# A change to a kernel

A Trainium2 kernel in raw Bass. Each change is traced through the code before it is run; then its result is given, and at the end why.

## The inputs

From the reference program:

~~~python
D_MODEL = 1024
BATCH = 1
SEQ = 512
DEPTH = 2
CTX_LEN = 256
GRID_W = 64
BLOCK = 128
WINDOW = 128
ROPE_BASE = 10000.0
EPS = 1e-6
NEG_INF = -1e30
H_A = 8
HKV_A = 2
G_A = H_A // HKV_A
HD_A = 64
SCALE_A = HD_A ** -0.5
H_B = 8
Q_LORA = 384
KV_LORA = 256
NOPE_B = 64
ROPE_B = 32
V_B = 64
SCALE_B = (NOPE_B + ROPE_B) ** -0.5
W_C = 512
CONV_K = 3
W_BRANCH = 512
IN_SIZES = (H_A * HD_A, HKV_A * HD_A, HKV_A * HD_A, W_BRANCH,
            Q_LORA, KV_LORA, ROPE_B, W_BRANCH,
            W_C, W_C, W_C, W_BRANCH,
            D_MODEL, D_MODEL, D_MODEL)
D_IN = sum(IN_SIZES)
HEAD_DIM = 64
Q_BLOCK = 128
NEG_BIG = -1e30
F_MIN = 1e-6
A_HEADS = 6
A_KV_HEADS = 2
ROPE_THETA = 10000.0
B_HEADS = 4
B_KEY_DIM = 64
B_CHUNK = 64
C_HEADS = 6
C_KV_HEADS = 2
C_BRANCHES = ((128, 1), (512, 4), (2048, 16))
D_FF = 2816
CONV_W = 3
A_W = A_HEADS * HEAD_DIM
B_W = B_HEADS * HEAD_DIM
B_K = B_HEADS * B_KEY_DIM
C_W = C_HEADS * HEAD_DIM
MIX_W = A_W + B_W + C_W
IN_W = sum(SPLITS)
def setup_inputs(seed=0):
    out = dict(first_inputs(seed))
    for name, value in second_inputs(seed + 1).items():
        if name != "x":
            out[name + "_2"] = value
    return out
def setup_inputs(seed=0):
    import zlib
    import numpy as np
    out = dict(_drawn_inputs(seed))
    spreads = {}
    factors = {'sink': 8.0,
     'g_qa': 8.0,
     'g_kva': 8.0,
     'b_ada_2': 2.681,
     'norm_g_2': 4.975,
     'a_q_norm_2': 8.0,
     'a_k_norm_2': 8.0,
     'b_out_norm_2': 8.0,
     'c_q_norm_2': 8.0,
     'c_k_norm_2': 8.0,
     'conv_b_2': 7.842}
    for name, (base, spread) in spreads.items():
        noise = np.random.default_rng([zlib.crc32(name.encode()), seed]).standard_normal(out[name].shape)
        drawn = base * np.exp(spread * noise) if base else spread * noise
        out[name] = jnp.asarray(drawn.astype(out[name].dtype))
    for name, factor in factors.items():
        out[name] = (out[name] * factor).astype(out[name].dtype)
    return out
~~~

## The kernel

This version passes the check below. Parts that the changes do not touch are left out, as marked.

~~~python
import numpy as np
import concourse.bass as bass
from concourse import mybir
from contextlib import ExitStack
F32 = mybir.dt.float32
F32R = mybir.dt.float32r
I32 = mybir.dt.int32
ALU = mybir.AluOpType
ACT = mybir.ActivationFunctionType
AX = mybir.AxisListType
P = 128
DM = 1024
KD = DM // P
SEQ = 512
CTX = 256
NT = SEQ + CTX
NXB = SEQ // P
NTB = NT // P
# ... lines 19 to 21 left out
NEG = -1e30
# ... lines 23 to 25 left out
HEADS_A, HEADS_B = 8, 8
SCALE_B = float(96) ** -0.5
# ... lines 28 to 34 left out
LEVELS = (4, 8, 16, 32, 64)
# ... lines 36 to 38 left out
    rows = []
# ... lines 40 to 63 left out
    for name, key, source, start, n in rows:
# ... lines 65 to 71 left out
VECTOR_BATCHES, COLUMN = vector_rows()
# ... lines 73 to 78 left out
def constants():
    ident = np.eye(P, dtype=np.float32)
    ones = np.ones((P, P), np.float32)
    blocks = np.kron(np.eye(2, dtype=np.float32), np.ones((64, 64), np.float32))
    def rotation(n, group):
        half = group // 2
# ... lines 85 to 90 left out
    rows = SEQ // 64
# ... lines 92 to 101 left out
    after = np.where(k <= q, 0.0, NEG).astype(np.float32)
    one = np.concatenate([ident, ones, blocks, rotation(P, 64), rotation(P, 32), prev, after,
                          np.cos(ang_a), np.sin(ang_a), np.cos(ang_b), np.sin(ang_b)], 1)
# ... lines 105 to 107 left out
    two = np.concatenate([np.cos(ang_2), np.sin(ang_2)], 1)
    d = np.arange(896)[None, :] - 384 - np.arange(P)[:, None]
    count = np.zeros(d.shape, np.float64)
# ... lines 111 to 113 left out
    bias = [np.where(count > 0, -float(s) * np.abs(d) + np.log(np.maximum(count, 1)), NEG) for s in slopes]
    bias = np.concatenate(bias, 1)
# ... lines 116 to 131 left out
ATTENTION_ROWS = rows_of(*[("mod2", 0, c) for c in range(ATTENTION_CHUNKS)])
FEED_ROWS = rows_of(("mod2", 0, MOD2_CHUNKS - 1), *[("mod2", 1, c) for c in range(MOD2_CHUNKS)])
class Ledger:
    def __init__(self, known):
        self.known, self.events, self.count = known, {}, {}
    def up(self, sem, key=None):
        n = self.count[sem.name] = self.count.get(sem.name, 0) + 1
        if key is not None:
            assert (sem.name, key) not in self.events, (sem.name, key)
            self.events[sem.name, key] = n
        return sem, 1
    def at(self, sem, key):
        if sem.name.startswith("evacuated"):
            return self.events["use", key]
        return self.known[sem.name, key] if self.known else 1
    def slot(self, key):
        return self.events["slot", key]
def program(nc, D, out, known, stop=None):
    led = Ledger(known)
    up, at = led.up, led.at
    ctx = ExitStack()
    with ctx:
        BASE = 16544
        ctx.enter_context(nc.sbuf_tensor("arena", [P, int(ARENA_KB * 256)], F32))
        def place(name, shape, kb, dt=F32):
            return nc.alloc_sbuf_tensor_at(name, shape, dt, offset=BASE + int(kb * 1024))
# ... lines 158 to 164 left out
        MA = R0 + 48
        MACC = place("MACC", [P, KD, NT], MA)
        MH = place("MH", [P, KD, NT], MA, F32R)
        WK = MA + 24
        RAWK = WK + 60
        NRAW, NWS = 3, 2
# ... lines 171 to 173 left out
        GV = [place(f"GV{i}", [P, NT], RAWK + 28 + 3 * i) for i in range(2)]
        CK = RAWK + 34
        VEC = place("VEC", [P, VCOLS], CK)
        CK += VCOLS * 4 / 1024
        CONST = place("CONST", [P, 7 * P], CK)
        CK += 7 * P * 4 / 1024
        ROPE = place("ROPE", [P, 4 * SEQ], CK)
        CK += 8
        ident, ones, blockones, rot_a, rot_32, mask_prev, mask_next = (CONST[:, i * P:(i + 1) * P] for i in range(7))
        cos_a, sin_a, cos_b, sin_b = (ROPE[:, i * SEQ:(i + 1) * SEQ] for i in range(4))
# ... lines 184 to 195 left out
        NMAX = place("NMAX", [P, 48], CK); CK += .1875
        RSUM = place("RSUM", [P, 48], CK); CK += .1875
# ... lines 198 to 207 left out
        YHE = place("YHE", [P, 4, NT], MA + 60, F32R)
        YLE = place("YLE", [P, 4, NT], MA + 72, F32R)
        SZE = [place(f"SZE{i}", [P, NT], MA + 24 + 3 * i) for i in range(2)]
        SGE = [place(f"SGE{i}", [P, NT], MA + kb) for i, kb in enumerate((30, 45))]
        TME = [place(f"TME{i}", [P, NT], MA + 33 + 3 * i) for i in range(2)]
# ... lines 213 to 216 left out
        QNH = place("QNH", [P, 3, NT], MA, F32R)
        QNL = place("QNL", [P, 3, NT], MA + 9, F32R)
        KVNH = place("KVNH", [P, 2, NT], MA + 18, F32R)
        KVNL = place("KVNL", [P, 2, NT], MA + 24, F32R)
        KR = place("KR", [P, NT], MA + 30)
        QA = place("QA", [P, 4, NT], MA + 33)
        KA = place("KA", [P, NT], MA + 45)
        VA = place("VA", [P, NTB, P], MA + 48)
        QLRAW = place("QLRAW", [P, 5, NT], MA + 51)
        SQM = [place(f"SQM{i}", [P, NT], MA + 66 + 3 * i) for i in range(3)]
        RSTDK = place("RSTDK", [P, NT], MA + 72)
        VCH = place("VCH", [P, NT], MA + 75)
        T1a = place("T1a", [P, SEQ], MA + 78)
        YUA = place("YUA", [P, 4, NT], MA + 33)
        SA = [place(f"SA{h}", [P, 640], MA + 51 + 2.5 * h) for h in range(2)]
# ... lines 232 to 245 stand in the diff
        MSUM = [place(f"MSUM{i}", [P, CHUNK], MA + 48 + 4 * i) for i in range(2)]
        VROWS = place("VROWS", [P, len(VECTOR_BATCHES) * P], MA + 77)
        WMOD = place("WMOD", [P, FIRST_CHUNKS * KD, CHUNK], MA)
        MROWS = place("MROWS", [P, 2 * FIRST_CHUNKS, 512], R0 + 24)
        CWIDE = place("CWIDE", [P, KD, 32], R0 + 32)
        PICK = place("PICK", [P, 2], R0 + 33)
        HH2 = place("HH2", [P, KD, SEQ], R0, F32R)
# ... lines 253 to 295 left out
        psum = [ctx.enter_context(nc.psum_tensor(f"ps{g}", [P, 1024], F32)) for g in range(4)]
        def sem(name):
            return ctx.enter_context(nc.semaphore(name))
        product_ready = sem("product_ready")
# ... lines 300 to 302 left out
        w_low = sem("w_low")
# ... lines 304 to 311 left out
        x_in = [sem(f"x_in{tb}") for tb in range(NTB)]
# ... lines 313 to 322 left out
        to_pe = sem("to_pe")
# ... lines 324 to 326 left out
        pool_out = sem("pool_out")
        units = []
        block = ctx.enter_context(nc.Block())
        def n_dmas(loads):
            return sum({"w_kvb_v": 2, "w_out_2": 5, "w_branch_a": 2}.get(x[0], 1) for x in loads)
# ... lines 332 to 334 left out
            return norm_low if "h" in key else split_low
        def at_split(key):
            return known["split", key] if known else 0
        PAIRS = [(j, qb) for j in range(HEADS_2 // 2) for qb in range(NXB)]
        def pair_probs(eng, a, l, n, h):
            key = (a, l, n, "s")
            if h == 1 and a == "a":
# ... lines 342 to 347 stand in the diff
        def segs(T):
            return [(0, SEQ)] if T == SEQ else [(0, SEQ), (SEQ, CTX)]
        def tokens(l):
            return NT if l == 0 else SEQ
        def merged(b):
            return (YH, YL, SZ, SG, TM) if b == 2 else (YHE, YLE, SZE, SGE, TME)
        def latent_units(l):
            got = []
            for j in range(HEADS_B // 2):
                for qb in range(NTB if l == 0 else NXB):
                    keys = [(0, SEQ)] if qb < NXB else []
                    got.append((j, qb, keys + [(SEQ, CTX)]))
            return got
        def window_units(l):
            got = []
            for j in range(HEADS_A // 2):
                for qb in range(NTB if l == 0 else NXB):
                    own, after = [(SEQ, CTX)], []
                    if qb < NXB:
                        first = max(qb - 1, 0)
                        own = [(first * P, (qb - first + 1) * P), (SEQ, CTX)]
                        after = [((qb + 1) * P, P)] if qb < NXB - 1 else []
                    tape = 0 if 0 < qb < NXB else P
                    got.append((j, qb, own + after, tape))
            return got
# ... lines 373 to 391 left out
        def attention_rows(l, n, window=False):
            half = len(ATTENTION_ROWS) // 2
# ... lines 394 to 402 left out
        def sum_tile(chunk, v):
# ... lines 404 to 406 left out
            slot = v if chunk[0] == "mod1" else chunk[2] % 2
# ... lines 408 to 446 left out
        def _(pe):
# ... lines 448 to 450 left out
            def open_group(key, g=None):
                if g is None:
                    if group[0] % 4 == held[0]:
                        group[0] += 1
                    g = group[0] % 4
                    group[0] += 1
                led.events["slot", key] = g
                if uses[g]:
                    pe.wait_ge(evacuated[g], uses[g])
                uses[g] += 1
                led.events["use", key] = uses[g]
                return psum[g]
            def take(key, loads):
                n = len(units)
                s = sum(1 for u in units if u[2])
                units.append((key, loads, True))
                led.events["unit", key] = n
                pe.wait_ge(w_low, s + 1)
                return WH[s % NWS], WL[s % NWS]
            def given_back(key):
                led.events["unit_used", key] = led.count[product_ready.name]
            def channels(ps, unit, kt, c0, width, H, L, T, k0=0, first=True, last=True, stride=P, new=None,
                         midway=None):
                wh, wl = unit
                for k in range(kt):
                    if midway is not None and k == kt // 2:
                        midway()
                    if new is not None:
                        pe.wait_ge(low_done(new(k0 + k)), at(low_done(new(k0 + k)), new(k0 + k)))
                    w = [x[:, k * stride + c0:k * stride + c0 + width] for x in (wh, wl)]
                    for i, (a, b) in enumerate(((w[0], H), (w[0], L), (w[1], H))):
                        for t0, tn in segs(T):
                            ins = nc.tensor.matmul(ps[0:width, t0:t0 + tn], a, b[:, k0 + k, t0:t0 + tn],
                                                   start=first and k == 0 and i == 0,
                                                   stop=last and k == kt - 1 and i == 2)
                return ins
            def token_major(ps, unit, kt, width, H, L, tb, off=0, stride=P):
                wh, wl = unit
# ... lines 489 to 669 left out
            def merge(l, b, T, first=None):
                for j in range(4):
# ... lines 672 to 674 left out
                    channels(ps, unit, KD, 0, P, HH, HL, T).then_inc(*up(product_ready, key))
# ... lines 676 to 695 left out
            def first_layer(l, first):
# ... lines 697 to 702 left out
                if l == 0:
                    pe.wait_ge(vec_in, 16 * sum(vector_dmas(b) for b in VECTOR_BATCHES[1:]))
# ... lines 705 to 716 left out
                nc.tensor.matmul(ps[:, 0:SEQ], rot_32, KR[:, 0:SEQ], start=True, stop=True).then_inc(
# ... lines 718 to 736 left out
                first = take((l, "zb", 0), z_load(l, 1, 0))
# ... lines 738 to 745 left out
                for m in range(KD):
                    unit = take((l, "wo", m), [("w_o", l * DM, KD, m * P, P, P)])
                    ps = open_group((l, "o", m))
                    channels(ps, unit, KD, 0, P, MH, ML, T, new=None if m else lambda k: (l, "m", k)).then_inc(*up(product_ready, (l, "o", m)))
                    given_back((l, "wo", m))
                first = take((l + 1, "qlb", 0), qlb_load(l + 1, 0)) if l + 1 < DEPTH else \
                    take(("2", 0) + FIRST_UNITS[0], first_load(0, 0))
                sum_accumulated((l, "post"), ACC, SQ, T, first)
                return first
            def latent_sum(l, name, n, T):
                ps = open_group((l, name))
                for i in range(n):
                    pe.wait_ge(act_out, at(act_out, ((l, name), "sq", i)))
                    for t0, tn in segs(T):
                        ins = nc.tensor.matmul(ps[:, t0:t0 + tn], ones, SQM[i][:, t0:t0 + tn], start=i == 0,
# ... lines 761 to 767 stand in the diff
                    ps = open_group((l, "qr_rot", t))
                    nc.tensor.matmul(ps[:, 0:SEQ], rot_32, QRP[:, t, 0:SEQ], start=True, stop=True).then_inc(
                        *up(product_ready, (l, "qr_rot", t)))
                for t in range(2):
                    unit = take((l, "wqr", t), qr_load(l, t)) if t else first
                    ps = open_group((l, "qr", t))
# ... lines 774 to 791 stand in the diff
                    token_major(ps, unit, 2, 512, KVNH, KVNL, tb, stride=512).then_inc(
                        *up(product_ready, (l, "vb", tb)))
                given_back((l, "wv"))
# ... lines 795 to 800 stand in the diff
                        got((l, "q", j))
# ... lines 802 to 828 stand in the diff
                    for h in range(2):
                        got(("B", l, n, "t", h))
                    if n == 0:
                        for tb in range(NTB):
                            got((l, "vb", tb))
                    o = [i for i, x in enumerate(parts) if x[0] == j and x[1] <= qb * P < x[1] + x[2]][0]
                    if o >= 2 and qb * P == parts[o][1]:
                        pe.wait_ge(act_out, at(act_out, ("B", l, "sums", o - 2)))
                    c = 512 * (o % 2) + qb * P - parts[o][1]
                    blocks = window_blocks(us[n])
                    for i, b in enumerate(blocks):
                        for h in range(2):
                            ins = nc.tensor.matmul(sums[64 * h:64 * h + 64, c:c + P],
                                                   VB[:, b, (2 * j + h) * 64:(2 * j + h + 1) * 64],
                                                   PT[n % 2][h][:, i * P:(i + 1) * P],
                                                   start=i == 0, stop=i == len(blocks) - 1)
                    ins.then_inc(*up(product_ready, ("B", l, n, "o")))
                pe.wait_ge(to_pe, at(to_pe, (l, "kr")))
                sums = open_group(("B", l, "sums"), 3)
# ... lines 848 to 857 left out
            def window_attention(l):
                us, parts = window_units(l), window_sums(l)
                N = len(us)
                def scores(n):
                    j, qb, keys, _ = us[n]
                    halves = [open_group(("A", l, n, "s", h), h) for h in range(2)]
                    c = 0
                    for i, (start, m) in enumerate(keys):
                        for h in range(2):
                            hs = slice(64 * h, 64 * h + 64)
# ... lines 868 to 878 left out
                def values(n):
                    j, qb, keys, _ = us[n]
# ... lines 881 to 889 left out
                    for i, b in enumerate(blocks):
                        for h in range(2):
                            hs = slice(64 * h, 64 * h + 64)
# ... lines 893 to 961 left out
            def beside(l):
                before = None
                for name, j in BESIDE:
                    wh, wl = w_in2(l, name, j)
# ... lines 966 to 1026 left out
            def pair_attention(l, a):
                def scores(n):
                    j, qb = PAIRS[n]
                    ps = open_group((a, l, n, "s"), n % 2)
                    for h in range(2):
                        hs = slice(64 * h, 64 * h + 64)
# ... lines 1033 to 1040 left out
                def values(n):
                    j, qb = PAIRS[n]
# ... lines 1043 to 1056 left out
                    for b in range(NXB):
                        for h in range(2):
                            hs = slice(64 * h, 64 * h + 64)
# ... lines 1060 to 1081 left out
            def recurrence(l, first):
# ... lines 1083 to 1087 left out
                for s, (t, d, i) in enumerate(ITEMS):
                    if not is_cross(s):
# ... lines 1090 to 1093 left out
                        for c in range(NXB):
                            for h in range(2):
                                hs = slice(64 * h, 64 * h + 64)
# ... lines 1097 to 1103 left out
                    halves = [open_group(("2", l, "cross", s, h)) for h in range(2)]
                    for n, (q, k, _, _) in enumerate(cross_blocks(d)):
                        for h in range(2):
                            hs = slice(64 * h, 64 * h + 64)
# ... lines 1108 to 1206 left out
        def _(sp):
# ... lines 1208 to 1226 left out
            for n, (key, loads, split) in enumerate(units):
# ... lines 1228 to 1232 left out
                for load in loads:
                    source, row0, kt, col, width, stride, off, base = (*load, 0, 0)[:8]
# ... lines 1235 to 1283 left out
        for n, (key, loads, split) in enumerate(units):
# ... lines 1285 to 1287 left out
            def ahead(key, by=1):
                upto = min(w_index(key) + by, len(split_units) - 1)
                while done[0] <= upto:
                    emit(done[0])
                    done[0] += 1
            return ahead
        @block.scalar
        def _(act):
            A = nc.scalar.activation
            def split_weights(s):
                n = split_units[s]
                act.wait_ge(loaded[n % NRAW], raw_count[n])
                if s >= NWS:
                    act.wait_ge(product_ready, led.events["unit_used", units[split_units[s - NWS]][0]])
                w = units[n]
                used = used_columns(w)
                A(WH[s % NWS][:, 0:used], RAW[n % NRAW][:, 0:used], ACT.Copy).then_inc(*up(w_high))
            ahead = make_ahead(act, split_weights)
            def ready(key):
                act.wait_ge(product_ready, at(product_ready, key))
                return psum[led.slot(key)]
            def freed(key):
                return up(evacuated[led.slot(key)], key)
            def value_is_there(n_key, source=None):
                if source:
                    act.wait_ge(evacuated[led.slot(source)], at(evacuated[led.slot(source)], source))
                else:
                    act.wait_ge(split_value, at(split_value, n_key))
            def high(n_key, H, T, source=None):
                n = at_split(n_key)
                value_is_there(n_key, source)
                A(H, GV[n % 2][:, 0:T], ACT.Copy).then_inc(*up(split_high, n_key))
# ... lines 1320 to 1336 left out
            def root_columns(key, T, n):
                ps = ready(key)
                A(RCOL[:, 0:T // P], ps[:, 0:T // P], ACT.Sqrt, bias=epsb[:, 0:1], scale=1.0 / n).then_inc(*freed(key))
            def keep_wide(key, wide, T):
                ps = ready((key, "wide"))
                A(wide[:, 0:T], ps[:, 0:T], ACT.Copy).then_inc(*freed((key, "wide")))
            def root(key, T, n, rstd):
                ps = ready(key)
                A(rstd[:, 0:T], ps[:, 0:T], ACT.Sqrt, bias=epsb[:, 0:1], scale=1.0 / n).then_inc(*freed(key))
            for tb in range(NTB):
                ps = ready(("xT", tb))
                A(XT[:, :, tb * P:(tb + 1) * P], ps[:, :].rearrange("p (k t) -> p k t", t=P), ACT.Copy).then_inc(
# ... lines 1349 to 1357 left out
            A(LB[:, 8:16], LB[:, 0:8], ACT.Exp).then_inc(*up(act_out, "lb_exp"))
            def latent_attention(l):
                us, parts = latent_units(l), window_sums(l)
                N = len(us)
                for n in range(N + 3):
                    if 1 <= n <= N:
                        key = ("B", l, n - 1, "t", 0)
                        keys = window_keys(us[n - 1])
                        ps = ready(key)
                        if n >= 3:
                            act.wait_ge(product_ready, at(product_ready, ("B", l, n - 3, "o")))
                        A(PT[(n - 1) % 2][0][:, 0:keys], ps[:, 0:keys], ACT.Copy).then_inc(*freed(key))
                    if n < N:
                        keys = window_keys(us[n])
                        for h in range(2):
                            key = ("B", l, n, "s", h)
                            act.wait_ge(to_act, at(to_act, ("B", l, n, h)))
# ... lines 1375 to 1381 stand in the diff
                            act.wait_ge(product_ready, at(product_ready, ("B", l, last, "o")))
                            A(YUB[:, j, t0:t0 + tn], psum[3][:, 512 * (o % 2):512 * (o % 2) + tn], ACT.Copy).then_inc(
                                *(freed(("B", l, "sums")) if o == len(parts) - 1 else up(act_out, ("B", l, "sums", o))))
            def window_attention(l):
                us, parts = window_units(l), window_sums(l)
                N = len(us)
                for n in range(N + 3):
                    if 1 <= n <= N:
                        key = ("A", l, n - 1, "t", 0)
                        keys = window_keys(us[n - 1])
# ... lines 1392 to 1394 left out
                        A(PTA[(n - 1) % 2][0][:, 0:keys], ps[:, 0:keys], ACT.Copy).then_inc(*freed(key))
                    if n < N:
                        keys = window_keys(us[n])
                        for h in range(2):
                            key = ("A", l, n, "s", h)
                            act.wait_ge(evacuated[led.slot(key)], at(evacuated[led.slot(key)], key))
# ... lines 1401 to 1403 left out
                            A(PA[n % 2][h][:, 0:keys], SA[h][:, 0:keys], ACT.Exp, bias=NMAX[:, c:c + 1], scale=-1.0,
                              accum_out=RSUM[:, c:c + 1]).then_inc(*up(probs_ready, ("A", l, n, h)))
                    for o, (j, t0, tn, last) in enumerate(parts):
                        if last == n - 3:
                            act.wait_ge(product_ready, at(product_ready, ("A", l, last, "o")))
                            A(YUA[:, j, t0:t0 + tn], psum[3][:, 512 * (o % 2):512 * (o % 2) + tn], ACT.Copy).then_inc(
                                *(freed(("A", l, "sums")) if o == len(parts) - 1 else up(act_out, ("A", l, "sums", o))))
                act.wait_ge(to_act, at(to_act, ("A", l, "sinks")))
                A(SMALL[:, 16:16 + 2 * N], SMALL[:, 16:16 + 2 * N], ACT.Exp).then_inc(*up(act_out, ("A", l, "sinks")))
# ... lines 1413 to 1426 left out
            def gates(l, b, T):
                for m0 in range(0, KD, 2):
                    ahead((l, "wb", b, m0))
                    for m in (m0, m0 + 1):
# ... lines 1431 to 1433 left out
                        if m >= 2:
                            old = (l, "br", b, m - 2)
                            act.wait_ge(evacuated[led.slot(old)], at(evacuated[led.slot(old)], old))
# ... lines 1437 to 1441 left out
            def first_layer(l):
# ... lines 1443 to 1455 left out
                for j in range(3):
# ... lines 1457 to 1460 left out
                    A(QLRAW[:, j, 0:T], ps[:, 0:T], ACT.Copy).then_inc(*freed(key))
                for j in range(2):
# ... lines 1463 to 1465 left out
                    A(QLRAW[:, 3 + j, :], ps[:, 0:NT], ACT.Copy).then_inc(*freed(key))
                    if j == 0:
                        root((l, "qlb"), T, 384, RSTD)
                    act.wait_ge(evacuated[led.slot(key)], at(evacuated[led.slot(key)], key))
# ... lines 1470 to 1475 left out
                A(KR[:, :], ps[:, 0:NT], ACT.Copy).then_inc(*freed(key))
# ... lines 1477 to 1480 left out
                A(VCH[:, :], ps[:, 0:NT], ACT.Copy).then_inc(*freed(key))
                for j in range(2):
                    high((l, "kvn", j), KVNH[:, j, :], NT)
                for j in range(5):
# ... lines 1485 to 1489 left out
                    A(dst, ps[:, 0:Tj], ACT.Copy, scale=0.125 if j < 4 else 1.0).then_inc(*freed(key))
                    if j == 0:
                        key = (l, "va")
                        ps = ready(key)
                        A(VA[:, :, :].rearrange("p b v -> p (b v)"), ps[:, 0:NT], ACT.Copy).then_inc(*freed(key))
                window_attention(l)
                for t in range(2):
                    key = (l, "qr", t)
                    ahead((l, "wqr", t))
# ... lines 1499 to 1512 stand in the diff
                    A(VB[:, tb, :], ps[:, 0:512], ACT.Copy).then_inc(*freed(key))
                latent_attention(l)
                merge(l, 1, T)
                merge(l, 0, T)
                for j in range(4):
                    key = (l, "cc", j)
                    ahead(key)
                    ps = ready(key)
                    if j:
                        act.wait_ge(evacuated[led.slot((l, "uc", j - 1))],
                                    at(evacuated[led.slot((l, "uc", j - 1))], (l, "uc", j - 1)))
                    A(CU[:, 0:T], ps[:, 0:T], ACT.Copy).then_inc(*freed(key))
# ... lines 1525 to 1529 left out
                for m in range(KD):
# ... lines 1531 to 1536 left out
                    for s, (t0, tn) in enumerate(segs(T)):
# ... lines 1538 to 1564 left out
            def beside_attention(l, a, n):
                if a == "a" and n == 0:
# ... lines 1567 to 1569 left out
                    A(HSUM[:, 56:64], ps[:, 0:8], ACT.Sqrt, bias=epsb[:, 0:1], scale=1.0 / 64).then_inc(*freed(key))
                    act.wait_ge(product_ready, at(product_ready, ("2", l, "b", 1, "sum")))
                    key = ("2", l, "b", "sum")
                    A(HSUM[:, 64:80], psum[led.slot(key)][:, 0:16], ACT.Sqrt, bias=epsb[:, 0:1],
                      scale=1.0 / 64).then_inc(*freed(key))
# ... lines 1575 to 1580 left out
            def pair_attention(l, a):
                N = len(PAIRS)
                for n in range(N + 3):
                    beside_attention(l, a, n)
                    if 1 <= n <= N:
# ... lines 1586 to 1589 left out
                        A(PT2[(n - 1) % 2][0][:, :], ps[:, 0:512], ACT.Copy).then_inc(*freed(key))
                    if n < N:
                        key = (a, l, n, "s")
                        for h in range(2):
                            if a == "c" and h == 1:
                                act.wait_ge(evacuated[led.slot(key)], at(evacuated[led.slot(key)], key))
# ... lines 1596 to 1601 left out
                            ins = A(P2[n % 2][h][:, :], src, ACT.Exp, bias=NMAX[:, c:c + 1],
                                    scale=-1.0 if a == "c" else 1.0, accum_out=RSUM[:, c:c + 1])
                            ins.then_inc(*(freed(key) if a == "a" and h else up(probs_ready, (a, l, n, h))))
                    if n >= 6 and (n - 6) % NXB == 0:
                        j = (n - 6) // NXB
                        act.wait_ge(product_ready, at(product_ready, (a, l, NXB * j + 3, "o")))
                        A(YU2[:, j, :], pair_sums(j), ACT.Copy).then_inc(*up(act_out, (a, l, "sums", j)))
# ... lines 1609 to 1623 left out
            def beside_kept(l, name, j):
# ... lines 1625 to 1633 left out
                else:
                    A(SS2[j % 2], halved(ps[:, 0:SEQ]), ACT.Square).then_inc(*up(act_out, ("2", l, a, j, "sq")))
                    A(QN2[a][:, j, :], ps[:, 0:SEQ], ACT.Copy,
                      scale=vec(f"{a}_q_norm_2" if j < 3 else f"{a}_k_norm_2", l)).then_inc(*freed(key))
# ... lines 1638 to 1654 left out
            def exponentials(l, s):
# ... lines 1656 to 1672 left out
                else:
                    half = LEVELS[i]
# ... lines 1675 to 1708 left out
            def second_layer(l):
# ... lines 1710 to 1727 left out
                for j in range(KF):
                    for s in range(2):
# ... lines 1730 to 1736 left out
                        A(U[:, :], ps[:, 0:SEQ], ACT.Identity, bias=vec("conv_b", l, c),
                          scale=vec("conv2", (l, 1), c)).then_inc(*up(act_out, ("2", l, "u", j, s)))
# ... lines 1739 to 1754 left out
            for tb in range(NXB):
                key = ("outT", tb)
                ps = ready(key)
                A(XOUT[:, tb, :], ps[:, 0:DM], ACT.Copy).then_inc(*up(act_out, key))
        @block.gpsimd
        def _(pool):
            def split_weights(s):
                n = split_units[s]
                pool.wait_ge(w_high, s + 1)
                if s >= NWS:
                    pool.wait_ge(product_ready, led.events["unit_used", units[split_units[s - NWS]][0]])
                used = used_columns(units[n])
                nc.gpsimd.tensor_tensor(WL[s % NWS][:, 0:used], RAW[n % NRAW][:, 0:used],
                                        WH[s % NWS][:, 0:used].bitcast(F32), ALU.subtract).then_inc(*up(w_low))
            ahead = make_ahead(pool, split_weights)
            def low(key, L, H, T):
                n = at_split(key)
                pool.wait_ge(split_high, at(split_high, key))
                nc.gpsimd.tensor_tensor(L, GV[n % 2][:, 0:T], H.bitcast(F32), ALU.subtract).then_inc(
# ... lines 1774 to 1783 left out
            def first_layer(l):
# ... lines 1785 to 1788 left out
                    ahead((l, "kvlb", j))
                for j in range(3):
                    low((l, "qn", j), QNL[:, j, 0:T], QNH[:, j, 0:T], T)
                ahead((l, "krb", 0))
                ahead((l, "vch", 0))
                for j in range(2):
                    low((l, "kvn", j), KVNL[:, j, :], KVNH[:, j, :], NT)
                for j in range(5):
# ... lines 1797 to 1804 stand in the diff
                        ahead((l, Z1[b], j), 2 if j < 3 else 1)
                        low((l, "y", b, j), YLE[:, j, 0:T], YHE[:, j, 0:T], T)
                    gates(l, b, T)
                for j in range(4):
                    for name in ("cc", "uc", "bc", "zc"):
                        ahead((l, name, j), 2 if name == "zc" else 1)
                    low((l, "y", 2, j), YL[:, j, 0:T], YH[:, j, 0:T], T)
# ... lines 1812 to 1818 left out
            def clear_diagonal(l, td):
# ... lines 1820 to 1823 left out
                nc.gpsimd.memset(DIAG[td % 2][:, :], 0.0).then_inc(*up(pool_out, ("2", l, "clear", td)))
# ... lines 1825 to 1860 left out
        def _(dve):
            V = nc.vector
            def ready(key):
                dve.wait_ge(product_ready, at(product_ready, key))
                return psum[led.slot(key)]
            def freed(key):
                return up(evacuated[led.slot(key)], key)
            def own(key):
                dve.wait_ge(evacuated[led.slot(key)], at(evacuated[led.slot(key)], key))
            def step(ins, key=None):
                s, _ = up(dve_step, key)
                ins.then_inc(s, 1)
                dve.wait_ge(s, led.count[s.name])
            def value(key):
# ... lines 1875 to 1878 left out
                if n >= 2:
                    done = low_done(split_n[n - 2])
                    dve.wait_ge(done, sum(1 for i in range(n - 1) if low_done(split_n[i]) is done))
# ... lines 1882 to 1884 left out
            def add_square(key, i, n, acc, sq, T):
# ... lines 1886 to 1891 left out
                else:
                    ins.then_inc(*up(to_pe, key))
                    dve.wait_ge(to_pe, led.count[to_pe.name])
# ... lines 1895 to 1900 left out
            def apply_norm(keys, x, scale, shift, rstd, H, L, T, rows=None):
# ... lines 1902 to 1910 left out
                for k in range(KD):
# ... lines 1912 to 1918 left out
                    else:
                        ins.then_inc(*valued(keys[k]))
                        dve.wait_ge(split_value, led.count[split_value.name])
# ... lines 1922 to 1929 left out
            V.tensor_reduce(PICK[:, :], ident.rearrange("p (g r) -> p r g", g=4)[:, 0:2, :], AX.X, ALU.add).then_inc(
# ... lines 1931 to 1961 left out
            def modulation_rows(rows):
                for chunk, k in rows:
# ... lines 1964 to 1974 left out
                    dve.wait_ge(dve_step, led.count[dve_step.name])
                    dve.wait_ge(mod_summed, led.count[mod_summed.name])
            def modulation_biases(rows):
                for chunk in completed(rows):
# ... lines 1979 to 1991 left out
                    dve.wait_ge(dve_step, led.count[dve_step.name])
            def first_modulation():
# ... lines 1994 to 2001 left out
                bias = VEC[:, COLUMN["b_mod", 0]:COLUMN["b_mod", 0] + n]
                step(V.tensor_tensor(MOD1[0][:, 0:n, 0], got[:, :, 0], bias, ALU.add))
                V.tensor_tensor(MOD1[0][:, 0:n, 1], got[:, :, 1], bias, ALU.add).then_inc(*freed(key))
                own(key)
            def rotate(key, x, cos, sin, temp, done):
                ps = ready(key)
                step(V.tensor_tensor(temp[:, :], ps[:, 0:SEQ], sin, ALU.mult))
                V.tensor_tensor(x, x, cos, ALU.mult).then_inc(*freed(key))
# ... lines 2010 to 2015 stand in the diff
                rotate((l, "qa_rot", j), x, cos_a, sin_a, T1a, (l, "qa", j))
            def pair_gate(l, b, j, T):
                key = (l, "yN", b, j)
                sz, yu = merged(b)[2][j % 2], (YUA, YUB)[b]
                ps = ready(key)
                own((l, Z1[b], j))
                if j == 0:
# ... lines 2023 to 2027 left out
                dve.wait_ge(split_value, led.count[split_value.name])
            def latent_attention(l):
                us = latent_units(l)
                N = len(us)
                for n in range(N + 1):
                    if n < N:
                        keys = window_keys(us[n])
                        for h in range(2):
                            ps = ready(("B", l, n, "s", h))
                            V.tensor_reduce(NMAX[:, 2 * n + h:2 * n + h + 1], ps[:, 0:keys], AX.X, ALU.max,
                                            negate=True).then_inc(*up(to_act, ("B", l, n, h)))
                    if n >= 1:
                        key = ("B", l, n - 1, "t", 1)
                        keys = window_keys(us[n - 1])
                        ps = ready(key)
                        if n >= 3:
                            dve.wait_ge(product_ready, at(product_ready, ("B", l, n - 3, "o")))
                        V.tensor_copy(PT[(n - 1) % 2][1][:, 0:keys], ps[:, 0:keys]).then_inc(*freed(key))
# ... lines 2046 to 2048 left out
                V.reciprocal(RINVB[:, 0:2 * N], RSUM[:, 0:2 * N]).then_inc(*up(to_pe, ("B", l, "inv")))
            def window_attention(l):
# ... lines 2051 to 2057 left out
                for n in range(N + 1):
                    if n < N:
                        j, qb, _, tape = us[n]
                        keys = window_keys(us[n])
                        for h in range(2):
# ... lines 2063 to 2067 left out
                            V.tensor_tensor_reduce(SA[h][:, 0:keys], ps[:, 0:keys], TAPE[:, tape:tape + keys], -1.0,
                                                   NSINK[:, low:low + 1], ALU.add, ALU.min,
                                                   NMAX[:, 2 * n + h:2 * n + h + 1]).then_inc(*freed(key))
                    if n >= 1:
                        key = ("A", l, n - 1, "t", 1)
                        keys = window_keys(us[n - 1])
# ... lines 2074 to 2076 left out
                        V.tensor_copy(PTA[(n - 1) % 2][1][:, 0:keys], ps[:, 0:keys]).then_inc(*freed(key))
# ... lines 2078 to 2118 left out
            def first_layer(l):
# ... lines 2120 to 2140 left out
                dve.wait_ge(split_value, led.count[split_value.name])
# ... lines 2142 to 2144 left out
                    gv = value((l, "kvn", j))
                    ins = V.scalar_tensor_tensor(gv[:, :], QLRAW[:, 3 + j, :], vec("g_kva", l, j), RSTDK[:, :],
                                                 ALU.mult, ALU.mult)
                    ins.then_inc(*valued((l, "kvn", j)))
                dve.wait_ge(split_value, led.count[split_value.name])
                own((l, "krb", 0))
                rotate((l, "kr_rot"), KR[:, 0:SEQ], cos_b, sin_b, T1a, (l, "kr"))
# ... lines 2152 to 2160 stand in the diff
                        pair_gate(l, b, j, T)
                        if l and b and j == 0:
                            modulation_biases(ATTENTION_ROWS[len(ATTENTION_ROWS) // 2:])
                    gates(l, b, T)
                for j in range(4):
                    ends = [0, SEQ + 1] + ([SEQ + 2, NT + 3] if T == NT else [])
                    for e in ends:
# ... lines 2168 to 2193 left out
                    dve.wait_ge(split_value, led.count[split_value.name])
# ... lines 2195 to 2225 left out
            def turn2(l, j):
# ... lines 2227 to 2235 left out
                dve.wait_ge(to_pe, led.count[to_pe.name])
# ... lines 2237 to 2264 left out
            def pair_attention(l, a):
                N = len(PAIRS)
                for n in range(N + 1):
                    if n < N:
                        j, qb = PAIRS[n]
# ... lines 2270 to 2494 left out
~~~

## The check

Each version is built for the chip and then run in the instruction-level simulator with its race detector on. The run must end, and the outputs must be finite and agree with the reference within bounds. A version can fail by a data race, a semaphore race, a deadlock, NaN or inf, wrong values, a read of memory that it has not written, or a refusal by the build. The simulator fills memory that was never written with NaN and refuses most reads of bytes that still belong to an earlier tile.

## Change 1, to the kernel above

~~~diff
--- before.py
+++ after.py
@@ -232,14 +232,14 @@
         PA = [[place(f"PA{i}{h}", [P, 640], MA + 56 + 5 * i + 2.5 * h) for h in range(2)] for i in range(2)]
         PTA = [[place(f"PTA{i}{h}", [P, 640], MA + 66 + 5 * i + 2.5 * h) for h in range(2)] for i in range(2)]
         TAPE = place("TAPE", [P, 640], MA + 76)
-        QNP = place("QNP", [P, 4, NT], MA + 48)
-        QRP = place("QRP", [P, 2, NT], MA + 60)
-        KNP = place("KNP", [P, 4, NT], MA + 66)
+        QS = place("QS", [P, HEADS_B, NT], MA + 48)
+        KS = [place(f"KS{h}", [P, NT], MA + kb) for h, kb in enumerate((0, 3, 6, 9, 12, 15, 45, 30))]
+        QRP = place("QRP", [P, 2, NT], MA + 72)
         T1 = place("T1", [P, SEQ], MA + 78)
-        VB = place("VB", [P, NTB, 512], MA)
+        VB = place("VB", [P, NTB, 512], MA + 72)
         YUB = place("YUB", [P, 4, NT], MA + 48)
-        PR = [[place(f"PR{i}{h}", [P, NT], MA + (78, 24)[i] + 3 * h) for h in range(2)] for i in range(2)]
-        PT = [[place(f"PT{i}{h}", [P, NT], MA + 12 + 6 * i + 3 * h) for h in range(2)] for i in range(2)]
+        PRS = [[place(f"PRS{i}{h}", [P, NT], RAWK + 12 + 4 * i + 8 * h) for h in range(2)] for i in range(NWS)]
+        PT = [[place(f"PT{i}{h}", [P, NT], MA + 18 + 6 * i + 3 * h) for h in range(2)] for i in range(2)]
         CU = place("CU", [P, NT], WK + 24)
         ZP = place("ZP", [P, NT + 4], WK + 27)
         CV = place("CV", [P, NT], WK + 31)
@@ -342,6 +342,18 @@
                 eng.wait_ge(evacuated[led.slot(key)], at(evacuated[led.slot(key)], key))
             else:
                 eng.wait_ge(probs_ready, at(probs_ready, (a, l, n, h)))
+        probs_slot = {}
+        def latent_probs(l, n, h):
+            return PRS[probs_slot[l]][h] if n % 2 else GV[h]
+        def nope_rows(head):
+            return slice(64 * (head % 2), 64 * (head % 2) + 64)
+        def rope_group(head):
+            return (2, 1, 3, 0)[head % 4]
+        def rope_rows(head):
+            return slice(32 * rope_group(head), 32 * rope_group(head) + 32)
+        def empty_rows(head):
+            g = rope_group(head) ^ 1
+            return slice(32 * g, 32 * g + 32)
         def vec(name, key, i=0):
             c = COLUMN[name, key] + i
             return VEC[:, c:c + 1]
@@ -761,7 +773,8 @@
                                                stop=i == n - 1)
                 ins.then_inc(*up(product_ready, (l, name)))
             def qr_load(l, t):
-                return [("w_qb", l * 384, 3, (4 * t + i) * 96 + 64, 32, P, 32 * i) for i in range(4)]
+                order = sorted(range(4 * t, 4 * t + 4), key=rope_group)
+                return [("w_qb", l * 384, 3, head * 96 + 64, 32, P, 32 * i) for i, head in enumerate(order)]
             def latent_projections(l, T, first):
                 def rotate_q(t):
                     got((l, "qr", t))
@@ -774,18 +787,21 @@
                     channels(ps, unit, 3, 0, P, QNH, QNL, T, new=None if t else lambda k: (l, "qn", k)).then_inc(
                         *up(product_ready, (l, "qr", t)))
                     given_back((l, "wqr", t))
+                for t in range(2):
+                    unit = take((l, "wq", t), [("w_qb", l * 384, 3, (4 * t + i) * 96, 64, 256, 64 * i) for i in range(4)])
+                    for j in (2 * t, 2 * t + 1):
+                        ps = open_group((l, "q", j))
+                        channels(ps, unit, 3, P * (j % 2), P, QNH, QNL, T, stride=256).then_inc(
+                            *up(product_ready, (l, "q", j)))
+                        if j % 2 == 0:
+                            rotate_q(t)
+                    given_back((l, "wq", t))
+                unit = take((l, "wk"), [("w_kvb", l * 256, 2, head * P, 64, 512, 64 * head) for head in range(HEADS_B)])
                 for j in range(4):
-                    unit = take((l, "wqk", j), [("w_qb", l * 384, 3, (2 * j + i) * 96, 64, P, 64 * i) for i in range(2)] +
-                                [("w_kvb", l * 256, 2, (2 * j + i) * P, 64, P, 64 * i, 384) for i in range(2)])
-                    ps = open_group((l, "q", j))
-                    channels(ps, unit, 3, 0, P, QNH, QNL, T).then_inc(*up(product_ready, (l, "q", j)))
-                    if j < 2:
-                        rotate_q(j)
                     ps = open_group((l, "k", j))
-                    wh, wl = unit
-                    channels(ps, (wh[:, 384:], wl[:, 384:]), 2, 0, P, KVNH, KVNL, NT,
+                    channels(ps, unit, 2, P * j, P, KVNH, KVNL, NT, stride=512,
                              new=None if j else lambda k: (l, "kvn", k)).then_inc(*up(product_ready, (l, "k", j)))
-                    given_back((l, "wqk", j))
+                given_back((l, "wk"))
                 unit = take((l, "wv"), [("w_kvb_v", l * 256, 2, 0, 512, 512)])
                 for tb in range(NTB):
                     ps = open_group((l, "vb", tb))
@@ -795,6 +811,7 @@
             def latent_attention(l):
                 us, parts = latent_units(l), window_sums(l)
                 N = len(us)
+                probs_slot[l] = sum(1 for u in units if u[2]) % NWS
                 def scores(n):
                     j, qb, keys = us[n]
                     if n and us[n - 1][0] != j or n == 0:
@@ -802,27 +819,23 @@
                         got((l, "k", j))
                         if j % 2 == 0:
                             pe.wait_ge(to_pe, at(to_pe, (l, "qr", j // 2)))
-                    halves = [open_group(("B", l, n, "s", h), h) for h in range(2)]
-                    qs, c = slice(qb * P, (qb + 1) * P), 0
-                    for i, (start, m) in enumerate(keys):
-                        for h in range(2):
-                            hs = slice(64 * h, 64 * h + 64)
-                            nc.tensor.matmul(halves[h][:, c:c + m], QNP[hs, j, qs], KNP[hs, j, start:start + m],
-                                             start=True, stop=False)
-                        for h in range(2):
-                            g = 32 * ((2 * j + h) % 4)
-                            ins = nc.tensor.matmul(halves[h][:, c:c + m], QRP[g:g + 32, j // 2, qs],
-                                                   KR[g:g + 32, start:start + m], start=False, stop=True,
-                                                   tile_position=(g, 0))
-                            if i == len(keys) - 1:
-                                ins.then_inc(*up(product_ready, ("B", l, n, "s", h)))
-                        c += m
+                            pe.wait_ge(pool_out, at(pool_out, (l, "empty", j // 2)))
+                        if j == 0:
+                            pe.wait_ge(to_pe, at(to_pe, (l, "kr", "kept")))
+                    qs = slice(qb * P, (qb + 1) * P)
+                    for h in range(2):
+                        half, c = open_group(("B", l, n, "s", h), h), 0
+                        for start, m in keys:
+                            ins = nc.tensor.matmul(half[:, c:c + m], QS[:, 2 * j + h, qs], KS[2 * j + h][:, start:start + m],
+                                                   start=True, stop=True)
+                            c += m
+                        ins.then_inc(*up(product_ready, ("B", l, n, "s", h)))
                 def transposes(n, h):
                     key = ("B", l, n, "s", h)
                     pe.wait_ge(evacuated[led.slot(key)], at(evacuated[led.slot(key)], key))
                     ps = open_group(("B", l, n, "t", h), 2)
                     for b in range(window_keys(us[n]) // P):
-                        ins = nc.tensor.transpose(ps[:, b * P:(b + 1) * P], PR[n % 2][h][:, b * P:(b + 1) * P], ident)
+                        ins = nc.tensor.transpose(ps[:, b * P:(b + 1) * P], latent_probs(l, n, h)[:, b * P:(b + 1) * P], ident)
                     ins.then_inc(*up(product_ready, ("B", l, n, "t", h)))
                 def values(n):
                     j, qb, keys = us[n]
@@ -1375,7 +1388,7 @@
                             if n >= 2:
                                 act.wait_ge(product_ready, at(product_ready, ("B", l, n - 2, "t", h)))
                             c = 2 * n + h
-                            A(PR[n % 2][h][:, 0:keys], psum[led.slot(key)][:, 0:keys], ACT.Exp, bias=NMAX[:, c:c + 1],
+                            A(latent_probs(l, n, h)[:, 0:keys], psum[led.slot(key)][:, 0:keys], ACT.Exp, bias=NMAX[:, c:c + 1],
                               accum_out=RSUM[:, c:c + 1]).then_inc(*freed(key))
                     for o, (j, t0, tn, last) in enumerate(parts):
                         if last == n - 3:
@@ -1499,14 +1512,26 @@
                     ps = ready(key)
                     A(QRP[:, t, 0:T], ps[:, 0:T], ACT.Copy, scale=SCALE_B).then_inc(*freed(key))
                 for j in range(4):
-                    ahead((l, "wqk", j))
+                    if j % 2 == 0:
+                        ahead((l, "wq", j // 2))
                     key = (l, "q", j)
                     ps = ready(key)
-                    A(QNP[:, j, 0:T], ps[:, 0:T], ACT.Copy, scale=SCALE_B).then_inc(*freed(key))
+                    for head in (2 * j, 2 * j + 1):
+                        rows = nope_rows(head)
+                        ins = A(QS[rows, head, 0:T], ps[rows, 0:T], ACT.Copy, scale=SCALE_B)
+                    ins.then_inc(*freed(key))
+                ahead((l, "wk"))
+                for j in range(4):
                     key = (l, "k", j)
                     ps = ready(key)
-                    A(KNP[:, j, :], ps[:, 0:NT], ACT.Copy).then_inc(*freed(key))
+                    if j == 3:
+                        act.wait_ge(to_pe, at(to_pe, (l, "kr", "kept")))
+                    for head in (2 * j, 2 * j + 1):
+                        rows = nope_rows(head)
+                        ins = A(KS[head][rows, :], ps[rows, 0:NT], ACT.Copy)
+                    ins.then_inc(*freed(key))
                 ahead((l, "wv"))
+                act.wait_ge(to_pe, at(to_pe, (l, "qr", 1)))
                 for tb in range(NTB):
                     key = (l, "vb", tb)
                     ps = ready(key)
@@ -1797,8 +1822,14 @@
                     ahead((l, "qa", j))
                 for t in range(2):
                     ahead((l, "wqr", t))
-                for j in range(4):
-                    ahead((l, "wqk", j))
+                last = len(window_units(l)) - 1
+                pool.wait_ge(product_ready, at(product_ready, ("A", l, last, "o")))
+                for t in range(2):
+                    for head in range(4 * t, 4 * t + 4):
+                        ins = nc.gpsimd.memset(QS[empty_rows(head), head, 0:T], 0.0)
+                    ins.then_inc(*up(pool_out, (l, "empty", t)))
+                    ahead((l, "wq", t))
+                ahead((l, "wk"))
                 ahead((l, "wv"))
                 for b in (1, 0):
                     for j in range(4):
@@ -2010,6 +2041,22 @@
                 own(key)
                 V.tensor_tensor(x, x, temp[:, :], ALU.add).then_inc(*up(to_pe, done))
                 dve.wait_ge(to_pe, led.count[to_pe.name])
+            def latent_keys(l, head):
+                rows = slice(64, P) if head % 2 == 0 else slice(0, 64)
+                return V.tensor_copy(KS[head][rows, :], KR[rows, :])
+            def rotate_q(l, t, T):
+                key, x = (l, "qr_rot", t), QRP[:, t, 0:SEQ]
+                ps = ready(key)
+                step(V.tensor_tensor(T1[:, :], ps[:, 0:SEQ], sin_b, ALU.mult))
+                V.tensor_tensor(x, x, cos_b, ALU.mult).then_inc(*freed(key))
+                own(key)
+                for head in range(4 * t, 4 * t + 4):
+                    rows = rope_rows(head)
+                    ins = V.tensor_tensor(QS[rows, head, 0:SEQ], QRP[rows, t, 0:SEQ], T1[rows, :], ALU.add)
+                    if T > SEQ:
+                        ins = V.tensor_copy(QS[rows, head, SEQ:T], QRP[rows, t, SEQ:T])
+                ins.then_inc(*up(to_pe, (l, "qr", t)))
+                dve.wait_ge(to_pe, led.count[to_pe.name])
             def rotate_a(l, j):
                 own((l, "qa", j))
                 x = QA[:, j, 0:SEQ] if j < 4 else KA[:, 0:SEQ]
@@ -2152,9 +2199,14 @@
                 for j in range(5):
                     rotate_a(l, j)
                 window_attention(l)
+                latent_keys(l, HEADS_B - 2)
                 for t in range(2):
                     own((l, "qr", t))
-                    rotate((l, "qr_rot", t), QRP[:, t, 0:SEQ], cos_b, sin_b, T1, (l, "qr", t))
+                    rotate_q(l, t, T)
+                dve.wait_ge(product_ready, at(product_ready, (l, "q", 3)))
+                for head in range(HEADS_B - 2):
+                    ins = latent_keys(l, head)
+                ins.then_inc(*up(to_pe, (l, "kr", "kept")))
                 latent_attention(l)
                 for b in (1, 0):
                     for j in range(4):
~~~

### Trace

1. The diff, hunk by hunk.
- Placement: `QS` MA+48..72, `KS[0..5]` MA+0..18, `KS[6]` MA+45, `KS[7]` MA+30, `QRP` MA+72..78, `VB` MA+72..84, `PRS` at RAWK+12+4i+8h, `PT` MA+18..30. `T1` (MA+78) and `YUB` (MA+48..60) stay.
- Helpers: `latent_probs` picks `PRS` or `GV`; row maps per head.
- `qr_load`: heads ordered by `rope_group`.
- PE projections: units `wq` (two), `wk` (one).
- `probs_slot[l]` set on PE.
- PE `scores`: one 128-row matmul per key segment; waits on `pool_out` "empty" and `to_pe` "kept".
- Transposes and Exp use `latent_probs`.
- ACT: half-tile copies into `QS`, `KS`; two new `to_pe` waits.
- Pool: memsets of `empty_rows`.
- DVE: `latent_keys`, `rotate_q`.
- DVE call order.

2. Row maps. Heads 0..3: nope rows 0-63, 64-127, 0-63, 64-127; rope groups 2, 1, 3, 0; empty groups 3, 0, 2, 1. Each head covers all 128 rows of `QS` exactly once. `order` sorted by group is heads 3, 1, 0, 2, so `QRP` group g holds the head whose `rope_group` is g. `KS` takes the 64 non-nope rows from `KR`, whose four groups the old code read as the same key rope. The algebra holds provided every `KS[head]` is filled.

3. Who writes the non-nope half of each `KS`? `latent_keys(l, HEADS_B - 2)` writes `KS[6][64:128]`. The loop `for head in range(HEADS_B - 2)` writes heads 0..5. No call has head 7. ACT writes `KS[7][nope_rows(7)]`, rows 64:128, at j = 3. So rows 0:64 under the name `KS7` have no writer in the printed lines.

4. Are those rows meant to be left in place? `KS[7]` is at kb 30, and `KR = place("KR", [P, NT], MA + 30)`, same shape. Head 7 is odd, so it needs `KR[0:64]`, which are the very bytes of `KS7` rows 0:64. ACT's `act.wait_ge(to_pe, at(to_pe, (l, "kr", "kept")))` at j == 3 keeps its overwrite of rows 64:128 behind DVE's copies out of `KR`; the earlier head-6 copy precedes the "kept" instruction on the DVE queue, which the Trainium skill, "PSUM — Partial Sum Buffer", calls strict FIFO. On silicon the values would be right. The bytes, however, were last written as `KR` (ACT's `A(KR[:, :], ...)`, then `rotate`), and the matmul reads `KS[2 * j + h][:, start:start + m]` over all 128 partitions. In layer 0 there are 6 units per j, so j = 3 starts at n = 18; at h = 1 it reads `KS7[0:64, 0:512]`, bytes that still belong to `KR`. The check refuses such a read. This happens on every schedule.

5. `GV[h]` as probabilities for even n. Written by Exp under its own name before the transposes read it. Previous readers: `high` and `low` for `(l, "kvn", j)`. PE waits on `low_done` for kvn 0 and 1 in `channels(... new=...)` at k-projection j = 0, before any score, and Exp follows the score through `to_act`. Reuse at n+2 is held by the wait on `("B", l, n - 2, "t", h)`. The next DVE write of `GV` is in `pair_gate`, behind `ready((l, "yN", b, j))`, a later PE product. Ordered.

6. `PRS[probs_slot[l]][h]`. For slot i: RAWK+12+4i and RAWK+20+4i, 3 KiB each, ending at most at RAWK+27, below `GV` at RAWK+28. With NRAW = 3 and NWS = 2 this sits where 4 KiB `WH`/`WL` slots would be, but their placement lines are left out. `latent_attention` runs after `take((l, "zb", 0))` or before it; that order is not printed either. `ahead((l, "wv"))` splits one unit past `wv`. If the count includes `zb 0`, the slot is that of `wv`, which is used up, and the following unit is split only in the merge. Not decidable from the printed lines; Exp writes under the name `PRS` before any read, while a later weight split rewrites its used columns.

7. `QS` against earlier tenants (`VA`, `SA`, `PA`, `PTA`, MA+48..76). Pool waits for `("A", l, last, "o")`, the last PE read of `VA`/`PTA`; that product follows the Exp reads of `SA` and the transposes. ACT writes after `ready((l, "q", j))`, later on PE. DVE writes after `ready((l, "qr_rot", t))`. The three writers touch disjoint partitions. Each memset starts at a multiple of 32 in SBUF, legal for GpSimd; the increment rides on the last of four, and the Trainium skill, "GPSIMD Engine Reference", warns that consecutive Pool instructions are not a barrier between cores. Whether the detector credits the first three is not settled by the print; a possible race only.

8. `QRP` at MA+72 overlaps `PTA[1][0]`, `PTA[1][1]` and `TAPE`. ACT writes it after `ready((l, "qr", t))`, a product PE issues after window attention. Closed by that wait.

9. `VB` over `QRP` and `T1`. Last readers: PE `qr_rot` matmuls and DVE `rotate_q`. `act.wait_ge(to_pe, at(to_pe, (l, "qr", 1)))` stands before the first `VB` copy, and DVE read the `qr_rot` result before that increment. This line closes it.

10. `T1` reuse across t: `rotate_q` ends with `dve.wait_ge(to_pe, ...)`. Inside, `step` and `own(key)` order the products before the adds. Both SBUF inputs of the add use the same `rows`, so start partitions agree.

11. `KS[0..5]` over `QNH`/`QNL` (MA+0..18). DVE waits for `(l, "q", 3)`, the last reader; ACT waits for `(l, "k", j)`, later still. `KS[6]` over `KA`: DVE copies right after its `window_attention`, whose `ready` on the last scores and transposes follows every read of `KA`. `PT` over `KVNH`/`KVNL`: written after transposes that follow the `vb` products on PE. All hold.

12. `YUB` over `QS`: `YUB[:, j]` covers `QS` head j. Part j = 0 is copied after the values of its last unit; for columns 0:512 that is n = 3, while units 4, 5 read `QS[:, 0, 512:768]`, disjoint columns. `YUB[:, 1]` lands on head 1, finished at n = 5. `YUB[:, 3]` on head 3, finished at n = 11. No overlap in time.

13. Weights and deadlock. `wq`: 3 × 256 = 768 columns; `wk`: 2 × 512 = 1024, the size of `wv`. Slices `k * stride + c0` match the load offsets. ACT's wait on "kept" needs `(l, "q", 3)` and `qr_rot` 1, both issued before k 3; their evacuations come earlier on ACT and DVE. Pool's wait on the last "o" needs no later split. Scores use PSUM groups 0 and 1 per h, segments 0:512 and 512:768 in separate banks, each `start=True`. No cycle.

14. Weighing. Certain on every schedule: the n = 18, h = 1 score matmul of layer 0 reads rows 0:64 of `KS7`, never written under that name and still held by `KR` (steps 3 and 4). Possible and earlier: a race on the memsets or on the `PRS` slot, neither shown by printed lines. The forecast is a refused read of another tile's bytes.

Verdict before the run: it reads memory that it has not written, or goes out of bounds (chance of passing: 27 in 100).

### Result

The version failed with a data race.

~~~text
RaceCondition: Serialization hazard (Pool instruction with Q7 core 6 writing SBUF partitions 96-111 then Pool instruction with Q7 core 0 writing SBUF partitions 96-111): the earlier instruction is Pool instruction #26 and engine Pool is only synchronized with Pool instructions through #24 when the current instruction issues; two Q7 cores both reading, or both writing, the same 16 SBUF partitions at the same time can corrupt data and hang the Pool engine (seen on trn2 hardware). Make the Pool engine wait for the earlier instruction's completion before it issues the current one.
Earlier instruction:
I-23060 :  PL TensorTensor wait:S[product_ready]>=156 out=[dt.float32r@WL0_62_set:[[1024, 128], [1, 768]]] in=[dt.float32@RAW2_59_set:[[1024, 128], [1, 768]], dt.float32@WH0_60_set:[[1024, 128], [1, 768]]] op=AluOpType.subtract  update:S[w_low]++1
Current instruction:
I-23062 :  PL Memset wait:S[product_ready]>=155 out=[dt.float32@QS_134_set+589824:[[6144, 32], [1, 768]]] mode=Const constant=0 
~~~

## Why change 1 failed

Another version passed the same check. Against the failing version:

~~~diff
--- before.py
+++ after.py
@@ -233,7 +233,7 @@
         PTA = [[place(f"PTA{i}{h}", [P, 640], MA + 66 + 5 * i + 2.5 * h) for h in range(2)] for i in range(2)]
         TAPE = place("TAPE", [P, 640], MA + 76)
         QS = place("QS", [P, HEADS_B, NT], MA + 48)
-        KS = [place(f"KS{h}", [P, NT], MA + kb) for h, kb in enumerate((0, 3, 6, 9, 12, 15, 45, 30))]
+        KS = [place(f"KS{h}", [P, NT], MA + kb) for h, kb in enumerate((0, 3, 6, 9, 12, 15, 45))] + [KR]
         QRP = place("QRP", [P, 2, NT], MA + 72)
         T1 = place("T1", [P, SEQ], MA + 78)
         VB = place("VB", [P, NTB, 512], MA + 72)
@@ -1825,9 +1825,11 @@
                 last = len(window_units(l)) - 1
                 pool.wait_ge(product_ready, at(product_ready, ("A", l, last, "o")))
                 for t in range(2):
+                    pool.wait_ge(w_low, led.count[w_low.name])
                     for head in range(4 * t, 4 * t + 4):
-                        ins = nc.gpsimd.memset(QS[empty_rows(head), head, 0:T], 0.0)
-                    ins.then_inc(*up(pool_out, (l, "empty", t)))
+                        nc.gpsimd.memset(QS[empty_rows(head), head, 0:T], 0.0).then_inc(
+                            *up(pool_out, (l, "empty", t) if head % 4 == 3 else None))
+                        pool.wait_ge(pool_out, led.count[pool_out.name])
                     ahead((l, "wq", t))
                 ahead((l, "wk"))
                 ahead((l, "wv"))
~~~

The message sets the rule: two Q7 cores writing the same 16 partitions at once can corrupt data and hang Pool. `ahead((l, "wqr", 1))` also splits the next unit, `wq` 0 (3 × 256 = 768 columns): I-23060, which writes `WL0` on all 128 partitions, core 6 taking 96-111. Next comes the new `memset(QS[empty_rows(head), head, 0:T], 0.0)` for head 0: group 2 ^ 1 = 3, partitions 96-127 (offset 589824 = 96 × 6144). The message gives its partitions 96-111 to core 0. The only wait between them is on `product_ready`, not on `w_low`, so the memset can issue while the subtract is in flight.

In the kernel before the change no printed Pool instruction takes a partition sub-range, so each core kept its own.

The repair's `pool.wait_ge(w_low, led.count[w_low.name])` makes Pool await the subtract; the `pool_out` wait after each memset separates the memsets and the next split. This is real ordering, a cure. By the message, the hazard was seen on trn2, so a chip is exposed too.

The trace in hindsight. Step 7 stood at the memsets and cited the right warning, but weighed only the increment on the last of four and ended with "a possible race only". It never looked at the Pool instruction just before the first memset: `ahead((l, "wqr", t))` emits `split_weights`, a 128-partition write, and the new wait names only `product_ready`. It called a 32-aligned start legal and did not ask which core serves it; these were the first printed Pool writes starting at partitions 96, 64 and 32, with no wait on a Pool instruction's completion on either side.

Step 14 did place a race on the memsets earlier than the `KS7` read at n = 18, but said that no printed line shows it, and so forecast the read. The `ahead` call, the wait on `product_ready` alone and the memsets that follow are all printed. That fault is absent from the passing version, whose list ends in `+ [KR]`; that the read would be refused is likely, not run. The unit counts and row maps of steps 2 to 4 recount correctly.

To carry over. When a change adds a GpSimd instruction on a partition sub-range that does not start at 0, list its neighbours on the Pool queue, those emitted by helpers such as `ahead` included, and look for a Pool wait or an explicit drain that shows each one complete, even where the tensors differ.
